# Moving the expert-stage transposes of the non-final layer from TensorE and PSUM to VectorE 32×32 block transposes

A Trainium2 kernel in raw Bass, reviewed for correctness before it was run.

## The reference

~~~python
import math
import jax, jax.numpy as jnp
from jax import lax
import numpy as np
D_MODEL = 1024
BATCH = 1
SEQ = 512
DEPTH = 2
CTX_LEN = 256
GRID_W = 64
HEAD_DIM = 64
N_HEADS_A = (D_MODEL // 2) // HEAD_DIM
N_KV_A = N_HEADS_A // 4
GQA_GROUP = N_HEADS_A // N_KV_A
WINDOW = 128
BLOCK = 128
BAND = BLOCK + 2 * WINDOW
CONV_CH = D_MODEL // 4
CONV_W = 3
DIFF_DIM = 32
N_HEADS_C = (D_MODEL // 4) // (2 * DIFF_DIM)
N_EXPERTS = 16
EXPERT_FF = D_MODEL
CAPACITY_FACTOR = 2
ROPE_THETA = 10000.0
EPS = 1e-6
NEG_INF = -1e30
A_Q = N_HEADS_A * HEAD_DIM
A_KV = N_KV_A * HEAD_DIM
C_QK = N_HEADS_C * 2 * DIFF_DIM
C_V = N_HEADS_C * 2 * DIFF_DIM
PROJ_SPLITS = (A_Q, A_KV, A_KV, CONV_CH, CONV_CH, CONV_CH, C_QK, C_QK, C_V)
PROJ_DIM = A_Q + 2 * A_KV + 3 * CONV_CH + 2 * C_QK + C_V
MIX_DIM = A_Q + CONV_CH + C_V
kernel_name = 'hybrid_parallel_heads_ec_moe_dit'
def _rmsnorm(x, g):
    xf = x.astype(jnp.float32)
    y = xf * lax.rsqrt(jnp.mean(xf * xf, axis=-1, keepdims=True) + EPS)
    return (y * g.astype(jnp.float32)).astype(x.dtype)
def _split_proj(p):
    outs, start = [], 0
    for w in PROJ_SPLITS:
        outs.append(p[..., start:start + w])
        start += w
    return outs
def _axial_angles(L, n):
    rows = L // GRID_W
    row = jnp.broadcast_to(jnp.arange(rows, dtype=jnp.float32)[:, None], (rows, GRID_W)).reshape(-1)
    col = jnp.broadcast_to(jnp.arange(GRID_W, dtype=jnp.float32)[None, :], (rows, GRID_W)).reshape(-1)
    inv = ROPE_THETA ** (-jnp.arange(0, n, 2, dtype=jnp.float32) / n)
    return row[:, None] * inv[None, :], col[:, None] * inv[None, :]
def _rotate(x, ang):
    shape = (1, ang.shape[0]) + (1,) * (x.ndim - 3) + (ang.shape[1],)
    cos = jnp.cos(ang).reshape(shape).astype(x.dtype)
    sin = jnp.sin(ang).reshape(shape).astype(x.dtype)
    x1, x2 = jnp.split(x, 2, axis=-1)
    return jnp.concatenate([x1 * cos - x2 * sin, x2 * cos + x1 * sin], axis=-1)
def _rope_2d(x):
    L, d = x.shape[1], x.shape[-1]
    ang_r, ang_c = _axial_angles(L, d // 2)
    xr, xc = jnp.split(x, 2, axis=-1)
    return jnp.concatenate([_rotate(xr, ang_r), _rotate(xc, ang_c)], axis=-1)
def _window_gqa(q, k, v, kc, vc, sink):
    B, L, H, dh = q.shape
    Lc = kc.shape[1]
    nblk = L // BLOCK
    qb = jnp.moveaxis((q * dh ** -0.5).reshape(B, nblk, BLOCK, N_KV_A, GQA_GROUP, dh), 1, 0)
    pad = ((0, 0), (WINDOW, WINDOW), (0, 0), (0, 0))
    kp = jnp.pad(k, pad)
    vp = jnp.pad(v, pad)
    sink_l = jnp.broadcast_to(sink.astype(jnp.float32).reshape(1, N_KV_A, GQA_GROUP, 1, 1),
                              (B, N_KV_A, GQA_GROUP, BLOCK, 1))
    def block(args):
        qi, i = args
        start = i * BLOCK
        kb = lax.dynamic_slice_in_dim(kp, start, BAND, axis=1)
        vb = lax.dynamic_slice_in_dim(vp, start, BAND, axis=1)
        qpos = start + jnp.arange(BLOCK)
        kpos = start - WINDOW + jnp.arange(BAND)
        ok = (jnp.abs(qpos[:, None] - kpos[None, :]) <= WINDOW) & (kpos >= 0)[None, :] & (kpos < L)[None, :]
        s_loc = jnp.einsum('bqkgd,bskd->bkgqs', qi, kb).astype(jnp.float32)
        s_loc = jnp.where(ok, s_loc, NEG_INF)
        s_ctx = jnp.einsum('bqkgd,bckd->bkgqc', qi, kc).astype(jnp.float32)
        p = jax.nn.softmax(jnp.concatenate([s_ctx, s_loc, sink_l], axis=-1), axis=-1).astype(v.dtype)
        return (jnp.einsum('bkgqc,bckd->bqkgd', p[..., :Lc], vc)
                + jnp.einsum('bkgqs,bskd->bqkgd', p[..., Lc:Lc + BAND], vb))
    out = lax.map(block, (qb, jnp.arange(nblk)))
    return jnp.moveaxis(out, 0, 1).reshape(B, L, H * dh)
def _ctx_gqa(qc, kc, vc, sink):
    B, Lc, H, dh = qc.shape
    qg = (qc * dh ** -0.5).reshape(B, Lc, N_KV_A, GQA_GROUP, dh)
    s = jnp.einsum('bqkgd,bckd->bkgqc', qg, kc).astype(jnp.float32)
    sink_l = jnp.broadcast_to(sink.astype(jnp.float32).reshape(1, N_KV_A, GQA_GROUP, 1, 1),
                              (B, N_KV_A, GQA_GROUP, Lc, 1))
    p = jax.nn.softmax(jnp.concatenate([s, sink_l], axis=-1), axis=-1)[..., :Lc].astype(vc.dtype)
    return jnp.einsum('bkgqc,bckd->bqkgd', p, vc).reshape(B, Lc, H * dh)
def _short_conv(h, gb, gc, w):
    L = h.shape[1]
    half = CONV_W // 2
    up = jnp.pad(gc * h, ((0, 0), (half, half), (0, 0)))
    y = sum(up[:, j:j + L] * w[j] for j in range(CONV_W))
    return gb * y
def _diff_weights(qi, K, lam):
    d = qi.shape[-1]
    s = jnp.einsum('bqhjd,bkhjd->bhjqk', qi * d ** -0.5, K).astype(jnp.float32)
    p = jax.nn.softmax(s, axis=-1)
    return p[:, :, 0] - lam * p[:, :, 1]
def _diff_attn_latent(q, k, v, kc, vc, lam):
    B, L, H, _, d = q.shape
    K = jnp.concatenate([kc, k], axis=1)
    V = jnp.concatenate([vc, v], axis=1)
    qb = jnp.moveaxis(q.reshape(B, L // BLOCK, BLOCK, H, 2, d), 1, 0)
    def block(qi):
        a = _diff_weights(qi, K, lam).astype(V.dtype)
        return jnp.einsum('bhqk,bkhe->bqhe', a, V)
    out = lax.map(block, qb)
    return jnp.moveaxis(out, 0, 1).reshape(B, L, H, 2 * d)
def _diff_attn_ctx(qc, kc, vc, lam):
    a = _diff_weights(qc, kc, lam).astype(vc.dtype)
    return jnp.einsum('bhqk,bkhe->bqhe', a, vc)
def _mixer(hx, hc, w_in, w_out, sink, conv_w, lam_p, subln, lam_init, need_ctx):
    B, L, _ = hx.shape
    Lc = hc.shape[1]
    qa, ka, va, cin, cb, cc, qd, kd, vd = _split_proj(hx @ w_in)
    qa_c, ka_c, va_c, cin_c, cb_c, cc_c, qd_c, kd_c, vd_c = _split_proj(hc @ w_in)
    ka_c = ka_c.reshape(B, Lc, N_KV_A, HEAD_DIM)
    va_c = va_c.reshape(B, Lc, N_KV_A, HEAD_DIM)
    ya = _window_gqa(_rope_2d(qa.reshape(B, L, N_HEADS_A, HEAD_DIM)),
                     _rope_2d(ka.reshape(B, L, N_KV_A, HEAD_DIM)),
                     va.reshape(B, L, N_KV_A, HEAD_DIM), ka_c, va_c, sink)
    yb = _short_conv(cin, cb, cc, conv_w)
    lp = lam_p.astype(jnp.float32)
    lam = jnp.exp(jnp.sum(lp[0] * lp[1])) - jnp.exp(jnp.sum(lp[2] * lp[3])) + lam_init
    kd_c = kd_c.reshape(B, Lc, N_HEADS_C, 2, DIFF_DIM)
    vd_c = vd_c.reshape(B, Lc, N_HEADS_C, 2 * DIFF_DIM)
    yd = _diff_attn_latent(_rope_2d(qd.reshape(B, L, N_HEADS_C, 2, DIFF_DIM)),
                           _rope_2d(kd.reshape(B, L, N_HEADS_C, 2, DIFF_DIM)),
                           vd.reshape(B, L, N_HEADS_C, 2 * DIFF_DIM), kd_c, vd_c, lam)
    yd = (_rmsnorm(yd, subln) * (1.0 - lam_init)).reshape(B, L, C_V)
    out_x = jnp.concatenate([ya, yb, yd], axis=-1) @ w_out
    if not need_ctx:
        return out_x, None
    yac = _ctx_gqa(qa_c.reshape(B, Lc, N_HEADS_A, HEAD_DIM), ka_c, va_c, sink)
    ybc = _short_conv(cin_c, cb_c, cc_c, conv_w)
    ydc = _diff_attn_ctx(qd_c.reshape(B, Lc, N_HEADS_C, 2, DIFF_DIM), kd_c, vd_c, lam)
    ydc = (_rmsnorm(ydc, subln) * (1.0 - lam_init)).reshape(B, Lc, C_V)
    out_c = jnp.concatenate([yac, ybc, ydc], axis=-1) @ w_out
    return out_x, out_c
def _ec_moe(h, router, w_gate, w_up, w_down):
    B, n, _ = h.shape
    cap = CAPACITY_FACTOR * n // N_EXPERTS
    aff = jax.nn.softmax((h @ router).astype(jnp.float32), axis=-1)
    g, idx = lax.top_k(jnp.swapaxes(aff, 1, 2), cap)
    bidx = jnp.arange(B)[:, None, None]
    xs = h[bidx, idx]
    a = jnp.einsum('becd,edf->becf', xs, w_gate)
    u = jnp.einsum('becd,edf->becf', xs, w_up)
    y = jnp.einsum('becf,efd->becd', jax.nn.silu(a) * u, w_down) * g[..., None].astype(h.dtype)
    return jnp.zeros_like(h).at[bidx, idx].add(y)
def setup_inputs(seed: int = 0) -> dict:
    key = jax.random.key(seed)
    ks = jax.random.split(key, 20)
    D = D_MODEL
    f32 = jnp.float32
    def nrm(k, shape, s):
        return jax.random.normal(k, shape, f32) * s
    return {
        'x': nrm(ks[0], (BATCH, SEQ, D), 1.0),
        'c': nrm(ks[1], (BATCH, D), 1.0),
        'ctx': nrm(ks[2], (BATCH, CTX_LEN, D), 1.0),
        'c_ctx': nrm(ks[3], (D,), 1.0),
        'w_ada': nrm(ks[4], (DEPTH, D, 6 * D), 0.5 * D ** -0.5),
        'b_ada': nrm(ks[5], (DEPTH, 6 * D), 0.02),
        'norm1': 1.0 + nrm(ks[6], (DEPTH, D), 0.02),
        'norm2': 1.0 + nrm(ks[7], (DEPTH, D), 0.02),
        'w_in': nrm(ks[8], (DEPTH, D, PROJ_DIM), D ** -0.5),
        'w_out': nrm(ks[9], (DEPTH, MIX_DIM, D), MIX_DIM ** -0.5),
        'attn_sink': nrm(ks[10], (DEPTH, N_HEADS_A), 0.5),
        'conv_w': nrm(ks[11], (DEPTH, CONV_W, CONV_CH), CONV_W ** -0.5),
        'diff_lambda': nrm(ks[12], (DEPTH, 4, DIFF_DIM), 0.1),
        'diff_subln': 1.0 + nrm(ks[13], (DEPTH, 2 * DIFF_DIM), 0.02),
        'router': nrm(ks[14], (DEPTH, D, N_EXPERTS), D ** -0.5),
        'w_gate': nrm(ks[15], (DEPTH, N_EXPERTS, D, EXPERT_FF), D ** -0.5),
        'w_up': nrm(ks[16], (DEPTH, N_EXPERTS, D, EXPERT_FF), D ** -0.5),
        'w_down': nrm(ks[17], (DEPTH, N_EXPERTS, EXPERT_FF, D), EXPERT_FF ** -0.5),
        'norm_final': 1.0 + nrm(ks[18], (D,), 0.02),
    }
def reference(x, c, ctx, c_ctx, w_ada, b_ada, norm1, norm2, w_in, w_out, attn_sink, conv_w,
              diff_lambda, diff_subln, router, w_gate, w_up, w_down, norm_final):
    silu_c = jax.nn.silu(c)
    silu_cc = jax.nn.silu(c_ctx)
    for l in range(DEPTH):
        need_ctx = l < DEPTH - 1
        mod_x = silu_c @ w_ada[l] + b_ada[l]
        mod_c = silu_cc @ w_ada[l] + b_ada[l]
        sh1, sc1, g1, sh2, sc2, g2 = jnp.split(mod_x[:, None, :], 6, axis=-1)
        csh1, csc1, cg1, csh2, csc2, cg2 = jnp.split(mod_c, 6, axis=-1)
        lam_init = 0.8 - 0.6 * math.exp(-0.3 * l)
        hx = _rmsnorm(x, norm1[l]) * (1.0 + sc1) + sh1
        hc = _rmsnorm(ctx, norm1[l]) * (1.0 + csc1) + csh1
        ox, oc = _mixer(hx, hc, w_in[l], w_out[l], attn_sink[l], conv_w[l], diff_lambda[l],
                        diff_subln[l], lam_init, need_ctx)
        x = x + g1 * ox
        hx2 = _rmsnorm(x, norm2[l]) * (1.0 + sc2) + sh2
        x = x + g2 * _ec_moe(hx2, router[l], w_gate[l], w_up[l], w_down[l])
        if need_ctx:
            ctx = ctx + cg1 * oc
            hc2 = _rmsnorm(ctx, norm2[l]) * (1.0 + csc2) + csh2
            ctx = ctx + cg2 * _ec_moe(hc2, router[l], w_gate[l], w_up[l], w_down[l])
    return _rmsnorm(x, norm_final)
_drawn_inputs = setup_inputs
def setup_inputs(seed=0):
    import zlib
    import numpy as np
    out = dict(_drawn_inputs(seed))
    spreads = {}
    factors = {'norm1': 5.367,
     'norm2': 6.235,
     'attn_sink': 8.0,
     'diff_subln': 190.915,
     'norm_final': 23.819,
     'diff_lambda': 2.739}
    for name, (base, spread) in spreads.items():
        noise = np.random.default_rng([zlib.crc32(name.encode()), seed]).standard_normal(out[name].shape)
        drawn = base * np.exp(spread * noise) if base else spread * noise
        out[name] = __import__('jax').numpy.asarray(drawn.astype(out[name].dtype))
    for name, factor in factors.items():
        out[name] = (out[name] * factor).astype(out[name].dtype)
    return out
~~~

## The kernel before

This version passed the check below.

Parts that the change does not touch are left out, as marked.

~~~python
import math
from contextlib import ExitStack
import numpy as np
import concourse.bass as bass
from concourse import mybir
F32 = mybir.dt.float32
F32R = mybir.dt.float32r
BF16 = mybir.dt.bfloat16
U32 = mybir.dt.uint32
ALU = mybir.AluOpType
ACT = mybir.ActivationFunctionType
AX_X = mybir.AxisListType.X
P = 128
GRID_W = 64
ROPE_THETA = 10000.0
EPS = 1e-6
MASKED = -1e30
RING = 12
SLOT = 2048
HEAD = 64
DIFF = 32
CAPACITY_FACTOR = 2
CONV_W = 3
SMALL = 174
LAMBDAS = 256
def rope_tables(seq):
# ... lines 27 to 39 left out
    return np.ascontiguousarray(tab.reshape(seq // P, P, -1).transpose(1, 0, 2))
def by_partition(w, rows, cols=None):
    k, n = w.shape[-2:]
    cols = cols or n
# ... lines 44 to 47 left out
def small_columns(c, c_ctx, norm1, norm2, conv_w, diff_subln, b_ada, attn_sink, diff_lambda):
    rows = [a.reshape(-1, P) for a in (c, c_ctx, norm1, norm2, conv_w, np.tile(diff_subln, (1, 2)), b_ada)]
    flat = [np.broadcast_to(a.reshape(1, -1), (P, a.size)) for a in (attn_sink, diff_lambda)]
    return np.ascontiguousarray(np.concatenate([a.T for a in rows] + flat, 1))
def build_program(nc, x, ctx, w_ada, w_in, w_out, router, w_gate, w_up, w_down, norm_final, small_in, rope, numbers, out):
    DEPTH, D = w_ada.shape[0], x.shape[2]
    PROJ = 256 * w_in.shape[1]
    SEQ, CTX = x.shape[1], ctx.shape[1]
    NX, NC = SEQ // P, CTX // P
    NB = NX + NC
    T = NB * P
    KD = D // P
    NE = router.shape[3]
    F = w_gate.shape[5]
    KF = F // P
    CAPX, CAPC = CAPACITY_FACTOR * SEQ // NE, CAPACITY_FACTOR * CTX // NE
    CAP = CAPX + CAPC
    HW = D // (2 * HEAD)
    NKV = HW // 4
    PAIRS = HW // 2
    HD = D // (8 * DIFF)
    NG = 2 * HD
    assert (D, F, KD, NX, NC, NE, HW, HD, PROJ) == (1024, 1024, 8, 4, 2, 16, 8, 4, 2304)
    assert (CAPX, CAPC) == (64, 32)
    UNITS_E = 12
    es = ExitStack()
    def sb(name, shape, dt=F32):
        return es.enter_context(nc.sbuf_tensor(name, shape, dt))
    def sem(name):
        return es.enter_context(nc.semaphore(name))
    res = nc.dram_tensor("residual", (T, D), F32, kind="Internal").ap()
    xnd = nc.dram_tensor("normed_rows", (T, D), F32, kind="Internal").ap()
# ... lines 80 to 82 left out
    BIG = 7680
# ... lines 84 to 97 left out
    NPROB = 6
    prob = [area(BIG + 9984 + 769 * n, 769) for n in range(NPROB)]
    PT = [area(BIG + 14598, 6, P), area(BIG + 15366, 6, P)]
    PT += [ring[:, 11, 768 * n:768 * n + 768].rearrange("p (a m) -> p a m", a=6) for n in range(2)]
    dout = ring[:, 10, 0:2 * T].rearrange("p (c m) -> p c m", c=2)
    WK = BIG + 14592
# ... lines 104 to 109 left out
    PADX, PADC = SEQ + 2, CTX + 2
# ... lines 111 to 134 left out
    LATE = [SLOT * n for n in range(6)]
    EXTRA = [LATE, [BIG + 10240, BIG + 12288, BIG + 14336] + LATE[0:4]]
    EARLY = [0, 3]
# ... lines 138 to 143 left out
    LISTS = 80
# ... lines 145 to 185 left out
    psum = es.enter_context(nc.psum_tensor("psum", [P, 4096], F32))
# ... lines 187 to 200 left out
    ADA_REST = [(0, g) for g in range(4, 12)] + [(l, g) for l in range(1, DEPTH) for g in range(12)]
    ADA_D = 2 * (NB + 1)
    ADA_SLOT, ADA_SLOTS = 5, 3
# ... lines 204 to 220 left out
    TURN = [RING + len(x) for x in EXTRA]
# ... lines 222 to 304 left out
    SUMS_AT, GAIN_AT = 2, 5
    def gain_chunk(l, st):
        c = st.i - 4 * nq(l) - GAIN_AT
        return divmod(c, 2) if st.kind == "W" and 0 <= c < 2 * nq(l) else None
    def sums_here(l, st):
        return st.i - 4 * nq(l) == SUMS_AT
    ATT = [attention(l) for l in range(DEPTH)]
# ... lines 312 to 319 left out
    def conv_piece(l, i):
        plan = conv_plan(l)
        return plan[i] if 0 <= i < len(plan) else (None, None, range(0))
    def ends(ks):
        return len(ks) > 0 and ks[-1] == KD - 1
    def conv_results(l, i):
        return sum(ends(ks) for _, _, ks in conv_plan(l)[:max(i, 0)])
    ADA_STEPS = (1, 3, 5, 7, 9, 11)
    def ada_at(l, i):
        return 4 + ADA_D + ADA_STEPS.index(i) if l == 0 and i in ADA_STEPS else None
    def reader_before(l, i):
        mine = set(ATT[l][i].pt)
        return max([st.pair + 1 for st in ATT[l][:i] if mine & set(st.pt)], default=0)
    def list_groups(l):
        latents = (0, NX, (0, 32), CAPX)
        return [latents, (NX, NB, (64,), CAPC)] if l < DEPTH - 1 else [latents]
    LISTS_AT, MERGED_AT = 3840, 256
    def signals(l):
        n = nq(l)
        s = dict.fromkeys("xn rt nt hd ha kvc ta ke vdc tb kde".split(), NB)
        s |= dict.fromkeys("pa pb".split(), NB - 1)
        s |= dict.fromkeys("rope ropeb".split(), NX)
        s |= dict.fromkeys("qe qde x1 ort orc oxn ot od oa lp lc lg".split(), n)
        s |= dict.fromkeys("S nm exp".split(), 16 * n)
        s |= dict.fromkeys("rc scaled T c4".split(), 8 * n)
        s |= dict.fromkeys("rl first".split(), 4 * n)
        s |= dict.fromkeys("AV mix".split(), 6 * n)
        s |= dict(dnorm=2 * n)
        s |= dict(cm=6 if l < DEPTH - 1 else 3, cx=3, ce=conv_results(l, 99))
        s |= dict.fromkeys("dsq dss drt dsr li".split(), 1)
        s |= dict.fromkeys("asub aexp aff aT pad rows ri".split(), len(list_groups(l)))
        s |= dict(gl=16, xtl=1, xsl=1) if l < DEPTH - 1 else dict(gl=0, xtl=0, xsl=0)
        s |= dict.fromkeys("xt xm xs gc silu he th hs yg".split(), NE)
        gates = 3 if l < DEPTH - 1 else 2
        both = l < DEPTH - 1
        s |= dict(tab=16, gx=gates, gxe=gates - 1, g2e=1, po=n - 1, gat=16 * NE, gc=NE)
        s |= dict(sc=16 * NE, sk=16 * NE, yf=NE + 1, gi=3 * (NE - 2), sa=0, ad=0) if both else dict(
            sc=0, sk=0, yf=0, gi=NE - 2, sa=2 * NE + 1, ad=2 * NE)
        s |= {f"nx{j}": 16 * len(range(j + 3 * (l > 0), NB, 3)) for j in range(3)}
        s |= {f"{name}{j}": 16 * len(range(j, n, 3)) for j in range(3) for name in ("ox", "stx")}
        if l == DEPTH - 1:
            s |= {f"stx{j}": 0 for j in range(3)}
        s |= {f"stn{j}": 16 * len(range(j, n, 2)) for j in range(2)}
        return s
    SIGNALS = [signals(l) for l in range(DEPTH)]
    stage_sem = {name: sem(name) for name in SIGNALS[0]}
    class Layer:
        def __init__(self, l):
            self.base = {name: sum(SIGNALS[j][name] for j in range(l)) for name in stage_sem}
        def __getitem__(self, name):
            return stage_sem[name]
        def __call__(self, name, value):
            return stage_sem[name], value + self.base[name]
    LS = [Layer(l) for l in range(DEPTH)]
    def mixc(k):
        return convo[:, k - 4, :] if k in (4, 5) else hT[:, k, :]
    def toks(b):
# ... lines 377 to 383 left out
    def row_n(l, t):
        return h_n[t % 2] if l == DEPTH - 1 else o_n[t % 2]
    def sums_at(part, blk, h, e=None):
        return (0, 2, 4, 6)[2 * (blk % 2) + h] if part and e == NE - 1 else 1 + 4 * (blk % 2) + 2 * h
    def rows_landed(l, t):
# ... lines 389 to 404 left out
    def done_o(l, t):
        return LS[l]("po", t + 1) if t < nq(l) - 1 else (free, spent(where[("wout", l)]) + 4)
    GATE0, UP, GATE, DOWN, DOWN_LAST = 0, 4, 8, 12, 8
    PAIR_LOOPS = (NE - 2) // 2
    def unit_no(l, e, m):
# ... lines 410 to 485 left out
    def _(pool):
# ... lines 487 to 512 left out
        for l in range(DEPTH):
            L = LS[l]
            def rows(b):
                if l == 0:
                    return x[0, toks(b), :] if b < NX else ctx[0, (b - NX) * P:(b - NX + 1) * P, :]
# ... lines 518 to 521 left out
            for t in range(NB):
                if t >= 3:
                    pool.wait_ge(*L("xn", t - 2))
                if t >= 3 or l == 0:
                    pool.dma_start(n_x[t % 3], rows(t)).then_inc(L[f"nx{t % 3}"], 16)
                if t == 2:
                    pool.dma_start(ropet, rope).then_inc(L["tab"], 16)
            for st in ATT[l]:
                if st.kind == "D":
                    pool.wait_ge(*L("rc", st.i + 1))
                    u = 2 * st.i
                    p0 = prob[u % NPROB][:, 0:st.keys]
                    pool.tensor_scalar(p0, p0, smx[:, 2, u % 8:u % 8 + 1], None, ALU.mult).then_inc(L["first"], 1)
            tq = nq(l) * P
            pool.wait_ge(*L("mix", 2 * nq(l)))
            pool.tensor_tensor(sqd[:, :, 0:tq], dout[:, :, 0:tq], dout[:, :, 0:tq], ALU.mult).then_inc(L["dsq"], 1)
            pool.wait_ge(*L("AV", 6 * nq(l)))
            for t in range(3):
                pool.dma_start(row_x(l, t), rows(t)).then_inc(L[f"ox{t % 3}"], 16)
            if l == DEPTH - 1:
                pool.wait_ge(*L("ox0", 16))
                pool.dma_start(row_x(l, 3), rows(3)).then_inc(L["ox0"], 16)
            for t in range(nq(l)):
                if l < DEPTH - 1:
# ... lines 546 to 549 left out
                if l < DEPTH - 1 and t + 3 < nq(l):
                    pool.wait_ge(*L(f"stx{t % 3}", 16 * (t // 3 + 1)))
                    pool.dma_start(o_x[t % 3], rows(t + 3)).then_inc(L[f"ox{t % 3}"], 16)
            for j in range(3 if l < DEPTH - 1 else 0):
                pool.wait_ge(*L(f"stx{j}", 16 * len(range(j, nq(l), 3))))
# ... lines 555 to 567 left out
            def gather():
                pool.indirect_dma_start(out=xg[l][0:n_tok, :], out_offset=None, in_=xnd,
                                        in_offset=bass.IndirectOffsetOnAxis(ap=gidx[0:n_tok, 0:1], axis=0)
                                        ).then_inc(L["gat"], 16)
            if l < DEPTH - 1:
                pool.indirect_dma_start(out=xg[l][0:CAPX, :], out_offset=None, in_=xnd,
# ... lines 574 to 576 left out
                pool.indirect_dma_start(out=xg[l][CAPX:CAP, :], out_offset=None, in_=xnd,
                                        in_offset=bass.IndirectOffsetOnAxis(ap=cidx[:, 0:1], axis=0)
                                        ).then_inc(L["gat"], 16)
                pool.wait_ge(*L("gl", 16))
            else:
                gather()
            pool.wait_ge(*L("gat", 16))
            pool.wait_ge(*L("xt", 1))
            plink(pool, pool.tensor_copy(gidx[0:n_tok, :], iT[0:n_tok, 1:2]))
            gather()
            if l == DEPTH - 1:
                with pool.Fori(0, NE - 2) as e:
                    pool.wait_ge(*L("gat", e * 16 + 32))
                    pool.wait_ge(*L("xt", e + 2))
                    pool.tensor_copy(gidx[0:n_tok, :], iT[0:n_tok, bass.ds(e + 2, 1)]).then_inc(L["gi"], 1)
                    pool.wait_ge(*L("gi", e + 1))
# ... lines 593 to 610 left out
            with pool.Fori(0, NE - 2) as e:
                pool.wait_ge(*L("gat", e * 16 + 32))
                pool.wait_ge(*L("xt", e + 2))
                pool.tensor_copy(gidx[0:n_tok, :], iT[0:n_tok, bass.ds(e + 2, 1)]).then_inc(L["gi"], 1)
                pool.wait_ge(*L("gi", e * gi_e + 1))
                idle(0)
                gather()
                pool.wait_ge(*L("yg", e + 1))
                pool.tensor_copy(sidx[:, 0:1], jT[:, 0, bass.ds(e, 1)]).then_inc(L["gi"], 1)
                if both:
# ... lines 621 to 630 left out
            for e in (NE - 2, NE - 1):
                plink(pool, pool.tensor_copy(sidx[:], jT[:, :, e]))
                pool.wait_ge(*L("yg", e + 1))
                add_latent()
                if both:
# ... lines 636 to 640 left out
    def _(act):
# ... lines 642 to 650 left out
        for l in range(DEPTH):
            L = LS[l]
# ... lines 653 to 774 left out
            if l == DEPTH - 1:
                act.wait_ge(*L("stn0", 16 * len(range(0, nq(l), 2))))
            act.activation(g2row[l][:, 0:n_col], psum[:, 0:n_col], ACT.Copy).then_inc(L["g2e"], 1)
            n_col = 512 if l == DEPTH - 1 else 768
            def silu(e, units_done):
                act.wait_ge(free, units_done)
                act.activation(sg[l][:, 0:n_col], psum[:, 1024:1024 + n_col], ACT.Silu).then_inc(L["silu"], 1)
            for e, _ in body_experts(act):
                silu(e, unit_no(l, e, UP) if isinstance(e, int) and e == 0
# ... lines 784 to 792 left out
    def _(pe):
# ... lines 794 to 831 left out
        for l in range(DEPTH):
            L = LS[l]
            last = l == DEPTH - 1
            for i in range(NB + 2):
# ... lines 836 to 862 left out
                if i >= 2:
# ... lines 864 to 874 left out
                    tr(bank(7, P), rk[t % 2][:, 0:P], ident[:])
                    tr(bank(7, P, P), rk[t % 2][:, P:2 * P], ident[:]).then_inc(L["ta"], 1)
            for i in range(NB + 1):
                if i < NB:
# ... lines 879 to 1041 left out
            for r in range(1 if last else 2):
                for k in range(KD):
                    ins = mm(bank(4 + 2 * r, P, k * P), mod[:, l, 16 + k, r:r + 1].broadcast_to([P, P]), ident[:],
                             start=True, stop=True)
                ins.then_inc(L["gx"], 1)
            def second_gates():
                pe.wait_ge(*L("x1", nq(l) - 1))
                for k in range(KD):
                    r0, c0 = 64 * (k // 4), (k % 4) * P
                    ins = mm(psum[r0:r0 + CAPX, c0:c0 + P], mod[:, l, 40 + k, 0:1].broadcast_to([P, CAPX]),
                             ident[:], start=True, stop=True)
                if not last:
                    for k in range(KD):
                        r0, c0 = 32 * (k // 2), 512 + (k % 2) * P
                        ins = mm(psum[r0:r0 + CAPC, c0:c0 + P], mod[:, l, 40 + k, 1:2].broadcast_to([P, CAPC]),
                                 ident[:], start=True, stop=True)
                ins.then_inc(L["gx"], 1)
            wo = where[("wout", l)]
# ... lines 1060 to 1073 left out
            def turned_rows(t):
# ... lines 1075 to 1080 left out
                for k in range(KD):
                    ins = tr(bank(4, P, k * P), row_n(l, t)[:, k * P:(k + 1) * P], ident[:])
                ins.then_inc(L["ot"], 1)
            def logit_parts(t):
# ... lines 1085 to 1099 left out
            def turn_lists(g):
                rows = list_groups(l)[g][2][-1] + NE
                pe.wait_ge(*L("aff", g + 1))
                for b in range(2):
                    ins = tr(psum[0:rows, LISTS_AT + b * P:LISTS_AT + (b + 1) * P], afft[:, b, 0:rows], ident[:])
                ins.then_inc(L["aT"], 1)
            def slots_across(g):
                pe.wait_ge(*L("pad", g + 1))
                for r0 in list_groups(l)[g][2]:
                    b, off = (5, 0) if r0 == 64 else (7 - r0 // 32, MERGED_AT)
                    mm(bank(b, NE, off), vpad[r0:r0 + NE, :], sel[r0:r0 + NE, :], start=True, stop=True)
                    ins = mm(bank(b, NE, off + NE), ipad[r0:r0 + NE, :], sel[r0:r0 + NE, :], start=True, stop=True)
                ins.then_inc(L["rows"], 1)
            for i in range(nq(l) + 1):
                if i < nq(l):
# ... lines 1115 to 1117 left out
                else:
                    second_gates()
                if i >= 1:
                    turned_rows(i - 1)
                if i == NX + 1:
                    turn_lists(0)
                if i < nq(l):
                    mixed_rows(i, range(4, 6))
                if i >= 1:
                    logit_parts(i - 1)
                if i < nq(l):
                    mixed_rows(i, range(6, 8))
                if i >= 1:
                    logits(i - 1)
            if last:
                turn_lists(0)
                slots_across(0)
            else:
                slots_across(0)
                turn_lists(1)
            pe.wait_ge(*L("ri", 1))
            pe.wait_ge(*L("g2e", 1))
            def turn_rows(e):
                pe.wait_ge(*L("gat", e * 16 + 16))
                rows, step = (CAPX, CAPX) if last else (CAP, P)
                for k in range(KD):
                    ins = tr(bank(0, rows, k * step), xg[l][0:rows, k * P:(k + 1) * P], ident[0:rows, 0:rows])
                ins.then_inc(L["xt"], 1)
            def product(e, m0, b, lhs, lhs_c, between=None):
                for q in range(4):
                    if q == 2 and between:
                        between(e)
                    weights, sem_of, value = long_place(l, UNITS_E * e + m0 + q)
                    pe.wait_ge(sem_of, value)
                    for kk in range(2):
                        k = 2 * q + kk
                        w = weights[:, kk * D:(kk + 1) * D]
                        if last:
                            for n in range(2):
                                ins = mm(psum[64 * n:64 * n + 64, b * 512:(b + 1) * 512], lhs(k),
                                         w[:, n * 512:(n + 1) * 512], start=k == 0, stop=k == KD - 1)
                        else:
                            for n in range(2):
                                for g in range(2):
                                    r0 = 64 * n + 32 * g
                                    ins = mm(psum[r0:r0 + 32, b * 512:(b + 1) * 512], lhs(k)[:, 32 * g:32 * g + 32],
                                             w[:, n * 512:(n + 1) * 512], start=k == 0, stop=k == KD - 1)
                            for j in range(4):
                                ins = mm(psum[32 * j:32 * j + 32, (b + 1) * 512:(b + 1) * 512 + 256], lhs_c(k),
                                         w[:, j * 256:(j + 1) * 256], start=k == 0, stop=k == KD - 1)
                    ins.then_inc(free, 1)
            def turn_gated(e):
                pe.wait_ge(*L("he", e + 1))
                for f in range(4 if last else 6):
                    ins = tr(bank(0, P, f * P), hrow[l][:, f * P:(f + 1) * P], ident[:])
                ins.then_inc(L["th"], 1)
            def latent_in(par):
                return lambda k: xs[l][par][:, k, 0:CAPX]
            def context_in(par):
                return lambda k: xs[l][par][:, k, CAPX:CAP]
            def latent_mid(k):
                return hTs[l][:, k % 4, 64 * (k // 4):64 * (k // 4) + 64]
            def context_mid(k):
                return hTs[l][:, 4 + k % 2, 32 * (k // 2):32 * (k // 2) + 32]
            def part_of_first(m0, b, latents, at_last=None):
                for q in range(4):
                    if q == 3 and at_last:
                        at_last()
                    weights, sem_of, value = long_place(l, m0 + q)
                    pe.wait_ge(sem_of, value)
                    for kk in range(2):
                        k = 2 * q + kk
                        w = weights[:, kk * D:(kk + 1) * D]
                        for j in range(4):
                            r0, n, g = 32 * j, j // 2, j % 2
                            if latents:
                                ins = mm(psum[r0:r0 + 32, b * 512:(b + 1) * 512], latent_in(0)(k)[:, 32 * g:32 * g + 32],
                                         w[:, n * 512:(n + 1) * 512], start=k == 0, stop=k == KD - 1)
                            else:
                                ins = mm(psum[r0:r0 + 32, (b + 1) * 512:(b + 1) * 512 + 256], context_in(0)(k),
                                         w[:, j * 256:(j + 1) * 256], start=k == 0, stop=k == KD - 1)
                    if not latents:
                        ins.then_inc(free, 1)
            def turn_context():
                pe.wait_ge(*L("gat", 16))
                for k in range(KD):
                    ins = tr(bank(0, CAPC, k * P + CAPX), xg[l][CAPX:CAP, k * P:(k + 1) * P], ident[CAPX:CAP, CAPX:CAP])
                ins.then_inc(L["xt"], 1)
            if last:
                mm(bank(0, NE), ident[:], sel[:], start=True, stop=True).then_inc(L["sa"], 1)
                turn_rows(0)
                pe.wait_ge(*L("xs", 1))
                product(0, GATE0, 2, latent_in(0), context_in(0))
            else:
                pe.wait_ge(*L("gl", 16))
                for k in range(KD):
                    ins = tr(bank(0, CAPX, k * P), xg[l][0:CAPX, k * P:(k + 1) * P], ident[0:CAPX, 0:CAPX])
                ins.then_inc(L["xtl"], 1)
                pe.wait_ge(*L("x1", nq(l)))
                pe.wait_ge(*L("xsl", 1))
                part_of_first(GATE0, 2, True, lambda: slots_across(1))
                part_of_first(UP, 4, True, turn_context)
                pe.wait_ge(*L("xs", 1))
                pe.wait_ge(*L("ri", 2))
                part_of_first(GATE0, 2, False)
                turn_rows(1)
                part_of_first(UP, 4, False)
            def to_tokens(e, part):
                pe.wait_ge(*L("yg", e + 1))
                if part == 0 or e < NE - 1:
                    pe.wait_ge(*L("ad", 2 * e + part))
                for blk in (2 * part, 2 * part + 1):
                    for h in range(2):
                        half = slice(64 * h, 64 * h + 64)
                        ins = mm(bank(sums_at(part, blk, h, e)), onehot[half, blk * P:(blk + 1) * P], yg[l][half, 0:512],
                                 start=True, stop=True)
                ins.then_inc(L["sa"], 1)
            for e, par in body_experts(pe, written_out=True):
                if e or last:
                    turn_rows(e + 1)
                    with_sums = last and e
                    product(e, UP, 4, latent_in(par), context_in(par),
                            (lambda e: to_tokens(e - 1, 0)) if with_sums else None)
                    if with_sums:
                        to_tokens(e - 1, 1)
                pe.wait_ge(*L("xs", e + 2))
                pe.wait_ge(*L("silu", e + 1))
                product(e, GATE, 2, latent_in(1 - par), context_in(1 - par), turn_gated)
                pe.wait_ge(*L("hs", e + 1))
                product(e, DOWN, 6, latent_mid, context_mid)
            e = NE - 1
            product(e, UP, 4, latent_in(1), context_in(1), (lambda e: to_tokens(e - 1, 0)) if last else None)
            if last:
                to_tokens(e - 1, 1)
            turn_gated(e)
            pe.wait_ge(*L("hs", e + 1))
            product(e, DOWN_LAST, 6, latent_mid, context_mid)
            if last:
                to_tokens(e, 0)
                to_tokens(e, 1)
    @block.vector
    def _(dve):
        tt, ts, stt = dve.tensor_tensor, dve.tensor_scalar, dve.scalar_tensor_tensor
        dve.memset(spread[:, 0:1], 2.0)
        dve.memset(spread[:, 2:3], 4.0)
        for h in range(2):
            dve.memset(spread[64 * h:64 * h + 64, 1:2], float(h))
        for j in range(4):
            dve.memset(spread[32 * j:32 * j + 32, 3:4], float(4 * SEQ + j))
        dlink(dve, dve.memset(halves[:], 0.0))
        for h in range(2):
            dve.memset(halves[64 * h:64 * h + 64, h:h + 1], 1.0 / HEAD)
        dve.wait_ge(s_cload, 16)
        for l in range(DEPTH):
            ts(sublc[:, l:l + 1], pack[:, 60 + l:61 + l], 1.0 - lam_init(l), None, ALU.mult)
        dve.wait_ge(s_lamr, 16)
        lv = lamr.rearrange("p (a two d) -> p a two d", two=2, d=DIFF)
        dlink(dve, tt(lamp[:].rearrange("p l j d -> p (l j) d"), lv[:, :, 0, :], lv[:, :, 1, :], ALU.mult))
        dve.tensor_reduce(lam2[:].rearrange("p l j -> p (l j)"), lamp[:].rearrange("p l j d -> p (l j) d"),
# ... lines 1277 to 1303 left out
        def normed(l, t):
            L = LS[l]
            dve.wait_ge(*L("rt", t + 1))
            dlink(dve, dve.reciprocal(stat[:, 2, t:t + 1], stat[:, 1, t:t + 1]))
            if t >= 2:
                dve.wait_ge(*L("nt", t - 1))
            ts(n_n[t % 2], n_x[t % 3], stat[:, 2, t:t + 1], None, ALU.mult).then_inc(L["xn"], 1)
        for gi in range(4):
            ada_row(gi, 2)
# ... lines 1313 to 1316 left out
        def swap_sin(src, n, dim, tab, tmp):
            h = dim // 4
            S = tab[:, dim:2 * dim]
# ... lines 1320 to 1326 left out
        for l in range(DEPTH):
            L = LS[l]
# ... lines 1329 to 1331 left out
            for i in range(NB + 2):
# ... lines 1333 to 1341 left out
                if 1 <= i <= NB and i - 1 < NX:
# ... lines 1343 to 1349 left out
                    C = swap_sin(bank(2 + t % 2), HW, HEAD, tab, rtmp)
# ... lines 1351 to 1369 left out
            for i in range(NB + 1):
# ... lines 1371 to 1374 left out
                if i < NX:
# ... lines 1376 to 1382 left out
                    C = swap_sin(bank(2 + t % 2), 16, DIFF, ropet[:, t, 2 * HEAD:], rtmp)
# ... lines 1384 to 1437 left out
            for i in range(len(steps) + 4):
# ... lines 1439 to 1450 left out
                if 1 <= i <= len(steps):
# ... lines 1452 to 1460 left out
                    else:
                        ts(p0, p0, smx[:, 2, u:u + 1], None, ALU.mult)
                        ts(p1, p1, smx[:, 2, u + 1:u + 2], None, ALU.mult).then_inc(L["scaled"], 1)
                if i < len(steps):
                    maximum(steps[i], 0)
# ... lines 1466 to 1500 left out
            def lists_in(g):
                rows = list_rows(g)
                dve.wait_ge(*L("aT", g + 1))
                if last:
                    dve.wait_ge(*L("stn0", 16 * len(range(0, nq(l), 2))))
                ins = dve.tensor_copy(work[l][rows, 0:2 * P], psum[rows, LISTS_AT:LISTS_AT + 2 * P])
                if g == 0:
                    ins.then_inc(L["li"], 1)
# ... lines 1509 to 1511 left out
            def best_eight(g, r):
                rows = list_rows(g)
                wk = work[l][rows, 0:2 * P]
                v8, i8 = vals[rows, 8 * r:8 * r + 8], idx[rows, 8 * r:8 * r + 8]
                dlink(dve, dve.max(v8, wk))
                dlink(dve, dve.max_index(i8, v8, wk))
# ... lines 1518 to 1521 left out
            def slots_out(g):
                for pad, lists in ((vpad, vals), (ipad, idx)):
                    if g == 0:
                        dve.tensor_copy(pad[0:NE, :].rearrange("p (h c) -> p h c", h=2), copies(lists[0:NE, :], CAPX))
                        ins = ts(pad[32:48, :].rearrange("p (h c) -> p h c", h=2), copies(lists[32:48, ::-1], CAPX),
                                 float(2 * P) if pad is ipad else 0.0, None, ALU.add)
                    else:
                        ins = dve.tensor_copy(pad[64:80, :].rearrange("p (h c) -> p h c", h=4),
# ... lines 1530 to 1533 left out
            def latents_merged():
                dve.wait_ge(*L("rows", 1))
                dlink(dve, dve.tensor_copy(high[:], bank(6, 2 * NE, MERGED_AT)))
                tt(first[:], low_v, high[:, 0:NE], ALU.is_ge)
                dlink(dve, tt(apart[:], low_i, high[:, NE:2 * NE], ALU.subtract))
                dlink(dve, tt(apart[:], apart[:], first[:], ALU.mult))
                dlink(dve, tt(token[:], high[:, NE:2 * NE], apart[:], ALU.add))
                dve.tensor_copy(iT[0:CAPX, :], token[0:CAPX, :]).then_inc(L["ri"], 1)
                tt(gT[:, 0, :], low_v, high[:, 0:NE], ALU.max)
                ts(jT[:, 0, :], token[:], spread[:, 0:1], spread[:, 1:2], ALU.mult, ALU.add)
                dve.wait_ge(*L("ri", 1))
            def context_placed():
                dve.wait_ge(*L("rows", 2))
                ts(cidx[:], ctx_i[0:CAPC, 0:1], float(SEQ), None, ALU.add)
                ts(iT[CAPX:CAP, :], ctx_i[CAPX:CAP, :], float(SEQ), None, ALU.add).then_inc(L["ri"], 1)
                dve.tensor_copy(gT[:, 1, :], ctx_v)
                ts(jT[:, 1, :], ctx_i, spread[:, 2:3], spread[:, 3:4], ALU.mult, ALU.add)
                dve.wait_ge(*L("ri", 2))
            n_col = 512 if last else 768
            dve.wait_ge(*L("gxe", 1 if last else 2))
            for t in range(nq(l)):
# ... lines 1555 to 1577 left out
                    ins = ts(o_h[t % 2][:, k, :], bank(4, P, k * P), acol[:, l, 1, k, s:s + 1],
                             mod[:, l, 24 + k, s:s + 1], ALU.mult, ALU.add)
                ins.then_inc(L["od"], 1)
                if t == NX:
                    lists_in(0)
                    for r in range(4):
                        best_eight(0, r)
                if t == NX + 1:
                    best_eight(0, 6)
                    best_eight(0, 7)
            if last:
                shifted(0)
                affinities(0)
                lists_in(0)
                for r in range(CAPX // 8):
                    best_eight(0, r)
            slots_out(0)
            latents_merged()
            n_set = 2
            if last:
                dve.tensor_copy(gT[:, 1, :], token[:])
            parts = [(0, 0, CAPX)] if last else [(0, 0, CAPX), (1, CAPX, CAP)]
            turned = psum[:, 0:512 if last else 1024].rearrange("p (k m) -> p k m", k=8)
            def rows_in(e, par):
                dve.wait_ge(*L("xt", e + 1))
                for s, a, b in parts:
                    ins = tt(xs[l][par][:, :, a:b], turned[:, :, a:b],
                             acol[:, l, 1, :, s:s + 1].broadcast_to([P, 8, b - a]), ALU.mult)
                ins.then_inc(L["xm"], 1)
                dve.wait_ge(*L("xm", e + 1))
                for s, a, b in parts:
                    ins = tt(xs[l][par][:, :, a:b], xs[l][par][:, :, a:b],
                             mod[:, l, 24:32, s:s + 1].broadcast_to([P, 8, b - a]), ALU.add)
                ins.then_inc(L["xs"], 1)
            def gated(e, units_done):
                if last and isinstance(e, int) and e == 0:
                    dve.wait_ge(*L("stn1", 16 * len(range(1, nq(l), 2))))
                dve.wait_ge(free, units_done)
                dve.wait_ge(*L("silu", e + 1))
                tt(hrow[l][:, 0:n_col], psum[:, 2048:2048 + n_col], sg[l][:, 0:n_col], ALU.mult).then_inc(L["he"], 1)
            def hidden_out(e):
                dve.wait_ge(*L("th", e + 1))
                dve.tensor_copy(hTs[l][:, 0:n_col // P, :], psum[:, 0:n_col].rearrange("p (f m) -> p f m", m=P)
                                ).then_inc(L["hs"], 1)
            def rows_out(e, units_done):
                if last:
                    dve.wait_ge(*L("sa", e * 2 + 1))
                else:
                    dve.wait_ge(*L("yf", e + 1))
                dve.tensor_copy(gcur[:, 0:n_set], gT[:, 0:n_set, e] if isinstance(e, int)
                                else gT[:, 0:n_set, bass.ds(e, 1)]).then_inc(L["gc"], 1)
                dve.wait_ge(*L("gc", e + 1))
                if last:
                    if isinstance(e, int) and e == 0:
                        dve.wait_ge(s_num, 16)
                    ts(onehot, modrow[:], gcur[:, 1:2], gcur[:, 0:1], ALU.is_equal, ALU.mult)
                dve.wait_ge(free, units_done)
                if isinstance(e, int) and e == 0:
                    dve.wait_ge(*L("g2e", 1))
                if last:
                    tt(yg[l][:, 0:512], bank(6), g2row[l][:, 0:512], ALU.mult).then_inc(L["yg"], 1)
                    return
                stt(yg[l][:, 0:512], bank(6), gcur[:, 0:1], g2row[l][:, 0:512], ALU.mult, ALU.mult)
                stt(yg[l][:, 512:768], bank(7, 256), gcur[:, 1:2], g2row[l][:, 512:768], ALU.mult, ALU.mult
                    ).then_inc(L["yg"], 1)
            def summed(e, part):
                dve.wait_ge(*L("sa", e * 2 + (part + 2)))
# ... lines 1645 to 1649 left out
            def first_latents():
                c0 = xs[l][0][:, :, 0:CAPX]
                dve.wait_ge(*L("xtl", 1))
                dlink(dve, tt(c0, turned[:, :, 0:CAPX], acol[:, l, 1, :, 0:1].broadcast_to([P, 8, CAPX]), ALU.mult))
                tt(c0, c0, mod[:, l, 24:32, 0:1].broadcast_to([P, 8, CAPX]), ALU.add).then_inc(L["xsl"], 1)
            def first_context():
                c1 = xs[l][0][:, :, CAPX:CAP]
                dve.wait_ge(*L("xt", 1))
                tt(c1, turned[:, :, CAPX:CAP], acol[:, l, 1, :, 1:2].broadcast_to([P, 8, CAPC]), ALU.mult
                   ).then_inc(L["xm"], 1)
                dve.wait_ge(*L("xm", 1))
                tt(c1, c1, mod[:, l, 24:32, 1:2].broadcast_to([P, 8, CAPC]), ALU.add).then_inc(L["xs"], 1)
            if last:
                rows_in(0, 0)
            else:
# ... lines 1665 to 1674 left out
                first_context()
            for e, par in body_experts(dve):
                first_one = isinstance(e, int) and e == 0
                if not first_one:
                    rows_out(e - 1, unit_no(l, e, DOWN + 4 - UNITS_E))
                rows_in(e + 1, 1 - par)
                if last and not first_one:
                    summed(e - 1, 0)
                gated(e, unit_no(l, e, UP + 4))
                if last and not first_one:
                    summed(e - 1, 1)
                hidden_out(e)
# ... lines 1687 to 1693 left out
            hidden_out(e)
            dve.wait_ge(*L("yg", e))
            rows_out(e, unit_no(l, e, DOWN_LAST + 4))
        def final_sum(t):
# ... lines 1698 to 1715 left out
_INS = ["x", "ctx", "w_ada", "w_in", "w_out", "router", "w_gate", "w_up", "w_down", "norm_final"]
_SMALL = ["c", "c_ctx", "norm1", "norm2", "conv_w", "diff_subln", "b_ada", "attn_sink", "diff_lambda"]
def kernel(**inputs):
# ... lines 1719 to 1732 left out
    args = [nc.dram_tensor(n, a.shape, mybir.dt.from_np(a.dtype), kind="ExternalInput").ap()
            for n, a in arrays.items()]
    args.append(nc.dram_tensor("out_y", shape, F32, kind="ExternalOutput").ap())
# ... lines 1736 to 1739 left out
~~~

## The change

In the layer that handles latent and context rows together, the gathered rows `xg` of experts 1 to 15 and the gated hidden rows `hrow` are no longer transposed on TensorE into PSUM banks 0 and 1. VectorE transposes them in 32×32 blocks straight into `xs` and `hTs`, then applies the modulation in place. This takes 14 transposes per expert off TensorE for experts 1 to 15, and the 6 of `hrow` for expert 0, along with their PSUM evacuations. The final layer keeps its TensorE path, and the signal count for `th` is adjusted to match.

~~~diff
--- before.py
+++ after.py
@@ -348,9 +348,10 @@
         s |= dict(cm=6 if l < DEPTH - 1 else 3, cx=3, ce=conv_results(l, 99))
         s |= dict.fromkeys("dsq dss drt dsr li".split(), 1)
         s |= dict.fromkeys("asub aexp aff aT pad rows ri".split(), len(list_groups(l)))
         s |= dict(gl=16, xtl=1, xsl=1) if l < DEPTH - 1 else dict(gl=0, xtl=0, xsl=0)
-        s |= dict.fromkeys("xt xm xs gc silu he th hs yg".split(), NE)
+        s |= dict.fromkeys("xt xm xs gc silu he hs yg".split(), NE)
+        s |= dict(th=NE if l == DEPTH - 1 else 0)
         gates = 3 if l < DEPTH - 1 else 2
         both = l < DEPTH - 1
         s |= dict(tab=16, gx=gates, gxe=gates - 1, g2e=1, po=n - 1, gat=16 * NE, gc=NE)
         s |= dict(sc=16 * NE, sk=16 * NE, yf=NE + 1, gi=3 * (NE - 2), sa=0, ad=0) if both else dict(
@@ -1138,11 +1139,10 @@
             pe.wait_ge(*L("ri", 1))
             pe.wait_ge(*L("g2e", 1))
             def turn_rows(e):
                 pe.wait_ge(*L("gat", e * 16 + 16))
-                rows, step = (CAPX, CAPX) if last else (CAP, P)
                 for k in range(KD):
-                    ins = tr(bank(0, rows, k * step), xg[l][0:rows, k * P:(k + 1) * P], ident[0:rows, 0:rows])
+                    ins = tr(bank(0, CAPX, k * CAPX), xg[l][0:CAPX, k * P:(k + 1) * P], ident[0:CAPX, 0:CAPX])
                 ins.then_inc(L["xt"], 1)
             def product(e, m0, b, lhs, lhs_c, between=None):
                 for q in range(4):
                     if q == 2 and between:
@@ -1167,9 +1167,9 @@
                                          w[:, j * 256:(j + 1) * 256], start=k == 0, stop=k == KD - 1)
                     ins.then_inc(free, 1)
             def turn_gated(e):
                 pe.wait_ge(*L("he", e + 1))
-                for f in range(4 if last else 6):
+                for f in range(4):
                     ins = tr(bank(0, P, f * P), hrow[l][:, f * P:(f + 1) * P], ident[:])
                 ins.then_inc(L["th"], 1)
             def latent_in(par):
                 return lambda k: xs[l][par][:, k, 0:CAPX]
@@ -1219,9 +1219,8 @@
                 part_of_first(UP, 4, True, turn_context)
                 pe.wait_ge(*L("xs", 1))
                 pe.wait_ge(*L("ri", 2))
                 part_of_first(GATE0, 2, False)
-                turn_rows(1)
                 part_of_first(UP, 4, False)
             def to_tokens(e, part):
                 pe.wait_ge(*L("yg", e + 1))
                 if part == 0 or e < NE - 1:
@@ -1232,25 +1231,26 @@
                         ins = mm(bank(sums_at(part, blk, h, e)), onehot[half, blk * P:(blk + 1) * P], yg[l][half, 0:512],
                                  start=True, stop=True)
                 ins.then_inc(L["sa"], 1)
             for e, par in body_experts(pe, written_out=True):
+                if last:
+                    turn_rows(e + 1)
                 if e or last:
-                    turn_rows(e + 1)
                     with_sums = last and e
                     product(e, UP, 4, latent_in(par), context_in(par),
                             (lambda e: to_tokens(e - 1, 0)) if with_sums else None)
                     if with_sums:
                         to_tokens(e - 1, 1)
                 pe.wait_ge(*L("xs", e + 2))
                 pe.wait_ge(*L("silu", e + 1))
-                product(e, GATE, 2, latent_in(1 - par), context_in(1 - par), turn_gated)
+                product(e, GATE, 2, latent_in(1 - par), context_in(1 - par), turn_gated if last else None)
                 pe.wait_ge(*L("hs", e + 1))
                 product(e, DOWN, 6, latent_mid, context_mid)
             e = NE - 1
             product(e, UP, 4, latent_in(1), context_in(1), (lambda e: to_tokens(e - 1, 0)) if last else None)
             if last:
                 to_tokens(e - 1, 1)
-            turn_gated(e)
+                turn_gated(e)
             pe.wait_ge(*L("hs", e + 1))
             product(e, DOWN_LAST, 6, latent_mid, context_mid)
             if last:
                 to_tokens(e, 0)
@@ -1598,11 +1598,19 @@
                 dve.tensor_copy(gT[:, 1, :], token[:])
             parts = [(0, 0, CAPX)] if last else [(0, 0, CAPX), (1, CAPX, CAP)]
             turned = psum[:, 0:512 if last else 1024].rearrange("p (k m) -> p k m", k=8)
             def rows_in(e, par):
+                if not last:
+                    dve.wait_ge(*L("gat", e * 16 + 16))
+                    for r in range(0, CAP, 32):
+                        quads = xg[l][r:r + 32, :].rearrange("p (k q c) -> p k q c", k=8, q=4)
+                        for q in range(4):
+                            ins = dve.transpose(xs[l][par][32 * q:32 * q + 32, :, r:r + 32], quads[:, :, q, :])
+                    ins.then_inc(L["xt"], 1)
                 dve.wait_ge(*L("xt", e + 1))
+                rows = turned if last else xs[l][par]
                 for s, a, b in parts:
-                    ins = tt(xs[l][par][:, :, a:b], turned[:, :, a:b],
+                    ins = tt(xs[l][par][:, :, a:b], rows[:, :, a:b],
                              acol[:, l, 1, :, s:s + 1].broadcast_to([P, 8, b - a]), ALU.mult)
                 ins.then_inc(L["xm"], 1)
                 dve.wait_ge(*L("xm", e + 1))
                 for s, a, b in parts:
@@ -1615,8 +1623,16 @@
                 dve.wait_ge(free, units_done)
                 dve.wait_ge(*L("silu", e + 1))
                 tt(hrow[l][:, 0:n_col], psum[:, 2048:2048 + n_col], sg[l][:, 0:n_col], ALU.mult).then_inc(L["he"], 1)
             def hidden_out(e):
+                if not last:
+                    dve.wait_ge(*L("he", e + 1))
+                    for r in range(0, P, 32):
+                        quads = hrow[l][r:r + 32, 0:n_col].rearrange("p (f q c) -> p f q c", q=4, c=32)
+                        for q in range(4):
+                            ins = dve.transpose(hTs[l][32 * q:32 * q + 32, :, r:r + 32], quads[:, :, q, :])
+                    ins.then_inc(L["hs"], 1)
+                    return
                 dve.wait_ge(*L("th", e + 1))
                 dve.tensor_copy(hTs[l][:, 0:n_col // P, :], psum[:, 0:n_col].rearrange("p (f m) -> p f m", m=P)
                                 ).then_inc(L["hs"], 1)
             def rows_out(e, units_done):
~~~

## The check

The check is the build for the chip, then a run in the instruction-level simulator with its race detector on. The run must end, and the outputs must be finite and agree with the reference within bounds. The ways it can end:

A. it passes
B. a data race: two accesses to the same memory (SBUF, PSUM or DRAM) that nothing orders, a PSUM bank conflict among them
C. a semaphore race: a wait that different increments can meet, or an increment or clear that is not ordered with a wait and can change what the wait sees
D. deadlock or hang: instructions wait on each other for ever, whether the build finds the cycle, the simulator stops, or the run times out
E. NaN or inf turns up in an output or on the way
F. wrong values: finite, but they differ from the reference by more than the check allows
G. a read of memory that was never written or still holds another tile's data, or an access out of bounds
H. the build refuses the kernel: no space, an operand or instruction that the hardware rules do not allow, or a check of the builder such as low-precision accumulation
I. the chip stops the program with an error

## The review, before the run

**Layout.** The Trainium skill's VectorE page says that its transpose works only on 32×32 blocks, so whole tiles must be assembled by hand.
- Rows: `quads[:, :, q, :]` is [32, 8, 32] and goes to `xs[l][par][32*q:32*q+32, :, r:r+32]`. So xs[32q+c, k, r+i] = xg[r+i, 128k+32q+c], as TensorE gave. r = 0, 32, 64 covers all 96 rows.
- Hidden: 768 columns split as f=6, q=4, c=32, with r over 128 partitions. This is also right, provided `hTs[0]` has exactly six middle entries. `latent_mid` and `context_mid` use indices 0 to 5.
- Start partitions are multiples of 32. A 3-D fp32 operand to `dve.transpose` is a small build risk.

**Counts in layer 0.**
- `xt`: `turn_context` gives 1 and `rows_in(1..15)` gives 15, so 16 = NE. TensorE's increment is ordered before VectorE's, because `first_context` waits for `xt` 1.
- `th`: no increments and no visible waits in layer 0, so the final layer's base becomes 0 and its 16 increments match.
- `he` and `hs`: still 16 each.

**xg.** VectorE waits for `gat` at `e * 16 + 16`. The Pool queue starts the next gather only after `xt` `e + 2`, now raised by the last transpose. This is safe.

**xs reuse.** Expert e+1 overwrites the buffer of expert e-1, last read by UP(e-1). `rows_out(e-1)` runs first on VectorE and waits `free` to 12e+4, the end of DOWN(e-1). This is safe.

**hTs reuse.** The same wait covers DOWN(e-1), the earlier reader. `hrow` is read and rewritten on VectorE with `hs`, DOWN and `free` in between. This is safe.

**PSUM banks 4 and 5.** UP(e+1) must follow `gated(e)`. TensorE waits for `hs` e+1 before DOWN(e), and `hs` follows `he`. This is safe.

**Deadlock.** Pool trip e waits for `xt` e+2 from VectorE trip e, which needs from Pool `yf` e and `gat` 16e+32, both raised by earlier Pool work. No cycle is visible.

**sg: the place that deserves the least trust.** `sg[l]` is one buffer, indexed by layer and not by parity. ScalarE writes it in `silu(e)` and VectorE reads it in `gated(e)`. The only wait in `silu` is `act.wait_ge(free, units_done)`, which guards the gate product in PSUM and says nothing directly about VectorE.

Previously the protection came through TensorE. GATE called `turn_gated` at `q == 2`, and its `pe.wait_ge(*L("he", e + 1))` came before the last two `free` increments of that product. A full `free` count therefore implied that VectorE had finished reading `sg`.

The change passes `turn_gated if last else None`, so layer 0 loses that wait. With numbers:
- TensorE trip 0 waits for `xs` 2 and `silu` 1, then runs GATE for expert 1 as units 8 to 11, bringing `free` to 12.
- `silu(1)` needs that `free` value and overwrites `sg[0][:, 0:768]`.
- `gated(0)` needs `free` 8 and `silu` 1, and reads the same columns.
- `xs` 2 comes from `rows_in(1)`, which precedes `gated(0)` on VectorE, so it does not show that the read has happened.
- TensorE's next dependence on `gated(0)` is `hs` 1, before DOWN. That is after `free` has reached 12.

Weight-slot recycling reaches back to older units only, so it gives no edge either. Nothing orders the VectorE read of `sg` with the next ScalarE write, and this repeats for every expert of layer 0. In practice the read may usually win, since 64 matmuls separate the events, but a happens-before detector reports it regardless of values. A `he` wait in the omitted tail of the ScalarE loop would close it. The old code did not need one, and `silu` itself shows none.

**Numerics.** The block transposes are plain moves and the modulation arithmetic is unchanged.

Chances: A 11%, B 76%, C 2%, D 3%, E 0%, F 1%, G 1%, H 6%, I 0%.

Forecast: B

## The result

The version failed with a data race.

~~~text
RaceCondition: Single-core race (core 0)
WRITE(arena) without proper synchronization with prior op READ(arena) which is DVE instruction #633, but this WRITE is only synchronized with DVE instructions through #632.
Prior Instruction I-12482 : DVE TensorTensor wait:S[silu]>=1 out=[dt.float32@arena_set+20736:[[25360, 128], [1, 768]]] in=[dt.float32@psum_set+2048:[[4096, 128], [1, 768]], dt.float32@arena_set+19712:[[25360, 128], [1, 768]]] op=AluOpType.mult  update:S[he]++1
Current Instruction I-1995 : ACT Activation wait:S[ring_free]>=R[Activation_tmp_1992] out=[dt.float32@arena_set+19712:[[25360, 128], [1, 768]]] in=[dt.float32@psum_set+1024:[[4096, 128], [1, 768]], 0, 1, 0] func=ActivationFunctionType.Silu  update:S[silu]++1
~~~

## The repair

A later version passed the same check. Against the failing version:

~~~diff
--- before.py
+++ after.py
@@ -773,18 +773,20 @@
             act.activation(aff[:, b0:b1, :], aff[:, b0:b1, :], ACT.Exp).then_inc(L["aexp"], 1)
             act.wait_ge(*L("gx", 2 if l == DEPTH - 1 else 3))
             n_col = 512 if l == DEPTH - 1 else 768
             if l == DEPTH - 1:
                 act.wait_ge(*L("stn0", 16 * len(range(0, nq(l), 2))))
             act.activation(g2row[l][:, 0:n_col], psum[:, 0:n_col], ACT.Copy).then_inc(L["g2e"], 1)
             n_col = 512 if l == DEPTH - 1 else 768
             def silu(e, units_done):
                 act.wait_ge(free, units_done)
+                if l < DEPTH - 1 and not (isinstance(e, int) and e == 0):
+                    act.wait_ge(*L("he", e))
                 act.activation(sg[l][:, 0:n_col], psum[:, 1024:1024 + n_col], ACT.Silu).then_inc(L["silu"], 1)
             for e, _ in body_experts(act):
                 silu(e, unit_no(l, e, UP) if isinstance(e, int) and e == 0
                      else unit_no(l, e, GATE + 4 - UNITS_E))
             silu(NE - 1, unit_no(l, NE - 1, GATE + 4 - UNITS_E))
             act.activation(rootx[:], eps[:], ACT.Sqrt)
         for t in range(NX):
             act.wait_ge(f_sum, t + 1)
             alink(act, act.activation(spare[t % 2], held[t], ACT.Square, accum_out=stat[:, 0, t:t + 1]))
~~~

## Why

**The fault.** In layer 0, the ScalarE write of `sg[l]` for one expert is not ordered after the VectorE read of `sg[l]` for the expert before. There is one `sg` buffer per layer, with no parity. `silu(e)` writes it and `gated(e)` reads it:

`tt(hrow[l][:, 0:n_col], psum[:, 2048:2048 + n_col], sg[l][:, 0:n_col], ALU.mult).then_inc(L["he"], 1)`

Apart from the loop, `silu` has only `act.wait_ge(free, units_done)`. That count belongs to TensorE. It orders ScalarE after a VectorE read only if TensorE waited for that read, directly or through other waits, before raising the count.

**What carried the order before.** `product(e, GATE, 2, ...)` called `turn_gated` at `q == 2`. Its first line is `pe.wait_ge(*L("he", e + 1))`. The last two `ins.then_inc(free, 1)` of that product therefore came after `gated(e)`, and the next `silu` needs the whole product. The wait looked as if it served only the transposes of `hrow`, but it also protected `sg`. The change passes `turn_gated if last else None`, so the transposes and the wait leave layer 0 together.

**The events.**
1. `silu(0)` writes `sg[0]`, and `silu` reaches 1.
2. VectorE finishes `rows_in(1, ...)`, and `xs` reaches 2. It then comes to `gated(0)`, which waits for its units and for `silu` 1.
3. TensorE, after UP of expert 0, waits for `xs` 2 and `silu` 1 and runs GATE for expert 1. By `UNITS_E * e + m0 + q` these are units 8 to 11, so `free` ends at 12, counted from the first expert unit of the layer.
4. `silu(1)` may now write `sg[0]`. Its known order against VectorE comes from the `xs` wait and ends before `gated(0)`.
5. TensorE next depends on `gated(0)` through `hs`, before DOWN, which is after `free` has already reached 12.

**The message agrees.** The prior instruction is a DVE multiply with `wait:S[silu]>=1`, 768 columns and `update:S[he]++1`. The width is that of layer 0, whose semaphore base is zero, so this is `gated(0)`. It reads `arena_set+19712`. The current instruction is a Silu that writes the same 768 columns, with a register-held `ring_free` threshold, so it comes from a rolled loop. The printout does not name its trip; by code order the next write after `gated(0)` is `silu(1)`. "Only synchronized with DVE instructions through #632" while the read is #633 says that the order stops just short of the read.

**The repair.** For layers other than the last, and every expert but the first, it adds `act.wait_ge(*L("he", e))` before the activation. `gated(e - 1)` raises `he` to `e` when it completes, so `silu(e)` now starts after that read. The first expert needs no wait, since nothing of this layer has read `sg[l]` yet. The final layer keeps `turn_gated`, hence the `l < DEPTH - 1`. No cycle arises: in layer 0 `gated(e - 1)` itself waits only for units and a `silu` that come earlier, and the repaired version ran to its end.

This cures the race and does not merely silence the detector, because it is the missing read-before-write edge. Nothing else in that diff does any work. The rest of the change passed unaltered, so the block transposes, the moved `xt` increments and the `th` count of zero in layer 0 were sound as far as the check shows.

**Not settled.** The prior read had already been recorded when the write was reported, and nothing printed shows that any wrong value was produced. An `sg` buffer doubled by parity would also need an ordering argument; not run.

## On a chip

The Trainium architecture page says that engines synchronise only through semaphores and that unsynchronised access to the same memory is a real hazard, so a late VectorE read could mix the next expert's Silu values into `hrow`. By the code, all 64 GATE matmuls lie between the last common point and the write, so the read probably wins as a rule; no chip run is shown.

## The review in hindsight

The review named the cause, the buffer and the letter. The deciding step was to ask what the removed call had ordered besides its own data: "A full `free` count therefore implied that VectorE had finished reading `sg`." It then counted `free` to 12 and showed that `xs` 2 falls before `gated(0)` and `hs` 1 falls too late. That is the gap the tool reported.

Two small points remain. The phrase "this repeats for every expert of layer 0" is one too many: the 16 experts give 15 pairs of a read and a following write, since no `silu` of layer 0 follows `gated(15)`. The remark that weight-slot recycling "reaches back to older units only" was stated without a quoted line; the result bears out the conclusion that no other edge existed.

## What to carry to other kernels

When work moves from one engine to another, list every wait that leaves with it and ask which other buffers those waits ordered, not only the data that the moved work handled. For each single-buffered tile, trace the path from the last read to the next write by another engine; a counter raised by a third engine covers the read only if that engine waited for the read, directly or through other waits, before raising it. If the path is gone, make the writer wait directly on the reader's own completion semaphore, as the repair here does with `he`, and check that the new wait closes no cycle.
